# A change to a kernel

A Trainium2 kernel in raw Bass for eight cores. Each change is traced through the code before it is run; then its result is given, and at the end why.

## The reference

~~~python
import jax, jax.numpy as jnp
from jax import lax
import numpy as np
D_MODEL = 1024
BATCH = 8
SEQ = 2048
DEPTH = 4
CHUNK = 64
Q_BLOCK = 128
EPS = 1e-6
NEG_INF = -1e30
FOX_HEADS = 8
FOX_HEAD_DIM = 64
FOX_WIDTH = FOX_HEADS * FOX_HEAD_DIM
CONV_WIDTH = D_MODEL - FOX_WIDTH
CONV_TAPS = 3
FOX_GATE_BIAS_MEAN = 2.0
AB_IN_COLS = 3 * FOX_WIDTH + FOX_HEADS + 3 * CONV_WIDTH
HGRN_HEADS = 8
HGRN_HEAD_DIM = D_MODEL // HGRN_HEADS
HGRN_WIDTH = HGRN_HEADS * HGRN_HEAD_DIM
C_IN_COLS = 4 * HGRN_WIDTH
FFN_HIDDEN = -(-8 * D_MODEL // (3 * 256)) * 256
N_AB_LAYERS = (DEPTH + 1) // 2
N_C_LAYERS = DEPTH // 2
kernel_name = "hybrid_fox_shortconv_hgrn2_trunk"
def rms_norm(x, g):
    xf = x.astype(jnp.float32)
    y = xf * lax.rsqrt(jnp.mean(xf * xf, axis=-1, keepdims=True) + EPS)
    return (y * g.astype(jnp.float32)).astype(x.dtype)
def forgetting_attention(q, k, v, f_logit):
    S = q.shape[1]
    scale = FOX_HEAD_DIM ** -0.5
    c = jnp.cumsum(jax.nn.log_sigmoid(f_logit.astype(jnp.float32)), axis=1)
    c = jnp.transpose(c, (0, 2, 1))
    outs = []
    for blk in range(S // Q_BLOCK):
        q0 = blk * Q_BLOCK
        q1 = q0 + Q_BLOCK
        s = jnp.einsum('bqhd,bkhd->bhqk', q[:, q0:q1], k[:, :q1],
                       preferred_element_type=jnp.float32) * scale
        s = s + c[:, :, q0:q1, None] - c[:, :, None, :q1]
        mask = (q0 + jnp.arange(Q_BLOCK))[:, None] >= jnp.arange(q1)[None, :]
        s = jnp.where(mask, s, NEG_INF)
        p = jax.nn.softmax(s, axis=-1)
        outs.append(jnp.einsum('bhqk,bkhd->bqhd', p.astype(v.dtype), v[:, :q1]))
    return jnp.concatenate(outs, axis=1)
def short_gated_conv(u_b, u_c, u_x, conv_w):
    S = u_x.shape[1]
    z = u_c * u_x
    zp = jnp.pad(z, ((0, 0), (CONV_TAPS - 1, 0), (0, 0)))
    y = conv_w[0] * zp[:, 0:S]
    for j in range(1, CONV_TAPS):
        y = y + conv_w[j] * zp[:, j:j + S]
    return u_b * y
def hgrn2_chunkwise(q, k, v, log_f):
    Bn, S, H, Dk = q.shape
    Dv = v.shape[-1]
    n = S // CHUNK
    def to_chunks(a):
        return jnp.transpose(a.reshape(Bn, n, CHUNK, H, a.shape[-1]), (1, 0, 3, 2, 4))
    qc, kc, vc, gc = to_chunks(q), to_chunks(k), to_chunks(v), to_chunks(log_f)
    causal = jnp.tril(jnp.ones((CHUNK, CHUNK), dtype=bool))
    def step(state, inp):
        qi, ki, vi, gi = inp
        b = jnp.cumsum(gi, axis=2)
        o_inter = jnp.einsum('bhtd,bhde->bhte', qi * jnp.exp(b), state)
        rel = jnp.where(causal[:, :, None], b[:, :, :, None, :] - b[:, :, None, :, :], -jnp.inf)
        a = jnp.einsum('bhtd,bhsd,bhtsd->bhts', qi, ki, jnp.exp(rel))
        o = o_inter + jnp.einsum('bhts,bhse->bhte', a, vi)
        b_last = b[:, :, -1]
        k_dec = ki * jnp.exp(b_last[:, :, None, :] - b)
        state = jnp.exp(b_last)[..., None] * state + jnp.einsum('bhsd,bhse->bhde', k_dec, vi)
        return state, o
    s0 = jnp.zeros((Bn, H, Dk, Dv), jnp.float32)
    _, o = lax.scan(step, s0, (qc, kc, vc, gc))
    return jnp.transpose(o, (1, 0, 3, 2, 4)).reshape(Bn, S, H, Dv)
def fox_conv_layer(h, w_in, f_bias, conv_w, w_out):
    Bn, S, _ = h.shape
    proj = h @ w_in
    cuts = [FOX_WIDTH, 2 * FOX_WIDTH, 3 * FOX_WIDTH, 3 * FOX_WIDTH + FOX_HEADS,
            3 * FOX_WIDTH + FOX_HEADS + CONV_WIDTH, 3 * FOX_WIDTH + FOX_HEADS + 2 * CONV_WIDTH]
    q, k, v, f_logit, u_b, u_c, u_x = jnp.split(proj, cuts, axis=-1)
    heads = lambda a: a.reshape(Bn, S, FOX_HEADS, FOX_HEAD_DIM)
    a_out = forgetting_attention(heads(q), heads(k), heads(v), f_logit + f_bias)
    a_out = a_out.reshape(Bn, S, FOX_WIDTH).astype(h.dtype)
    b_out = short_gated_conv(u_b, u_c, u_x, conv_w).astype(h.dtype)
    return (jnp.concatenate([a_out, b_out], axis=-1) @ w_out).astype(h.dtype)
def hgrn2_layer(h, w_in, lower_bound, head_norm, w_out):
    Bn, S, _ = h.shape
    proj = (h @ w_in).astype(jnp.float32)
    q, f_logit, i_in, g_out = jnp.split(proj, 4, axis=-1)
    f = lower_bound + (1.0 - lower_bound) * jax.nn.sigmoid(f_logit)
    log_f = jnp.log(f)
    k = 1.0 - f
    heads = lambda a: a.reshape(Bn, S, HGRN_HEADS, HGRN_HEAD_DIM)
    o = hgrn2_chunkwise(heads(q), heads(k), heads(i_in), heads(log_f))
    o = o * lax.rsqrt(jnp.mean(o * o, axis=-1, keepdims=True) + EPS)
    o = o * head_norm.astype(jnp.float32).reshape(HGRN_HEADS, HGRN_HEAD_DIM)
    o = o.reshape(Bn, S, HGRN_WIDTH) * jax.nn.silu(g_out)
    return (o.astype(h.dtype) @ w_out).astype(h.dtype)
def swiglu(h, w_in, w_out):
    gate, up = jnp.split(h @ w_in, 2, axis=-1)
    return ((jax.nn.silu(gate) * up) @ w_out).astype(h.dtype)
def setup_inputs(seed: int = 0) -> dict:
    key = jax.random.key(seed)
    ks = jax.random.split(key, 14)
    f32 = jnp.float32
    def w(k, shape, fan_in):
        return jax.random.normal(k, shape, f32) * (fan_in ** -0.5)
    def gain(k, shape):
        return 1.0 + 0.02 * jax.random.normal(k, shape, f32)
    return {
        "x": jax.random.normal(ks[0], (BATCH, SEQ, D_MODEL), f32),
        "norm_mix": gain(ks[1], (DEPTH, D_MODEL)),
        "norm_ffn": gain(ks[2], (DEPTH, D_MODEL)),
        "final_norm": gain(ks[3], (D_MODEL,)),
        "ab_w_in": w(ks[4], (N_AB_LAYERS, D_MODEL, AB_IN_COLS), D_MODEL),
        "fox_f_bias": FOX_GATE_BIAS_MEAN + 0.5 * jax.random.normal(ks[5], (N_AB_LAYERS, FOX_HEADS), f32),
        "conv_w": w(ks[6], (N_AB_LAYERS, CONV_TAPS, CONV_WIDTH), CONV_TAPS),
        "ab_w_out": w(ks[7], (N_AB_LAYERS, D_MODEL, D_MODEL), D_MODEL),
        "c_w_in": w(ks[8], (N_C_LAYERS, D_MODEL, C_IN_COLS), D_MODEL),
        "c_lower_bounds": 0.5 * jax.random.normal(ks[9], (N_C_LAYERS, HGRN_WIDTH), f32),
        "c_head_norm": gain(ks[10], (N_C_LAYERS, HGRN_WIDTH)),
        "c_w_out": w(ks[11], (N_C_LAYERS, HGRN_WIDTH, D_MODEL), HGRN_WIDTH),
        "ffn_w_in": w(ks[12], (DEPTH, D_MODEL, 2 * FFN_HIDDEN), D_MODEL),
        "ffn_w_out": w(ks[13], (DEPTH, FFN_HIDDEN, D_MODEL), FFN_HIDDEN),
    }
def reference(x, norm_mix, norm_ffn, final_norm, ab_w_in, fox_f_bias, conv_w, ab_w_out,
              c_w_in, c_lower_bounds, c_head_norm, c_w_out, ffn_w_in, ffn_w_out):
    lb = jax.nn.softmax(c_lower_bounds.astype(jnp.float32), axis=0)
    lb = jnp.cumsum(lb, axis=0) - lb[0]
    for layer in range(DEPTH):
        h = rms_norm(x, norm_mix[layer])
        j = layer // 2
        if layer % 2 == 0:
            mix = fox_conv_layer(h, ab_w_in[j], fox_f_bias[j], conv_w[j], ab_w_out[j])
        else:
            mix = hgrn2_layer(h, c_w_in[j], lb[j], c_head_norm[j], c_w_out[j])
        x = x + mix.astype(x.dtype)
        h = rms_norm(x, norm_ffn[layer])
        x = x + swiglu(h, ffn_w_in[layer], ffn_w_out[layer]).astype(x.dtype)
    return rms_norm(x, final_norm)
~~~

## The kernel

This version passes the check below. Parts that the changes do not touch are left out, as marked.

~~~python
import contextlib
import numpy as np
import concourse.bass as bass
import concourse.mybir as mybir
from concourse.bass_utils import run_bass_kernel_spmd
F32 = mybir.dt.float32
BF16 = mybir.dt.bfloat16
AF = mybir.ActivationFunctionType
ALU = mybir.AluOpType
S = 2048
D = 1024
NKC = 8
# ... lines 13 to 36 left out
K_ONES = 128
# ... lines 38 to 61 left out
        self.res = list(res)
class Tracker:
# ... lines 64 to 70 left out
    def _wait(self, eng, reads, writes):
# ... lines 72 to 77 left out
        for so, v in deps.items():
            if so is eng and eng.skip_self:
                continue
            if eng.waited.get(so, 0) >= v:
# ... lines 82 to 84 left out
    def op(self, eng, fn, reads=(), writes=()):
        if self.plan:
            return
        self._wait(eng, reads, writes)
        inst = fn()
        eng.cnt += 1
        inst.then_inc(eng.sem, 1)
        for r in reads:
            r.readers[eng] = eng.cnt
        for w in writes:
            w.writers[eng] = eng.cnt
    def dma(self, q, so, fn, reads=(), writes=()):
# ... lines 97 to 99 left out
        inst = fn()
# ... lines 101 to 106 left out
def flat_res(*items):
    out = []
    for it in items:
        if isinstance(it, Res):
            out.append(it)
        elif isinstance(it, Buf):
            out.extend(it.res)
        else:
            for x in it:
                out.extend(flat_res(x))
    return out
def build(layers, final, n_ab, n_c, n_ffn, comps=("mix", "ffn")):
    nc = bass.Bass("TRN2", target_bir_lowering=False)
    es = contextlib.ExitStack()
    T = Tracker()
# ... lines 122 to 140 left out
    with es:
        def sb(name, shape, dt):
            return es.enter_context(nc.sbuf_tensor(name, list(shape), dt))
# ... lines 144 to 150 left out
        hmid = sb("hmid", [128, 16], F32)
        gsc = sb("gsc", [128, 2, 3, 16], F32)
        ps = es.enter_context(nc.psum_tensor("ps", [128, 8, 512], F32))
        psf = ps[:, :, :].rearrange("p b c -> p (b c)")
        PE = Eng(nc, es, "pe", nc.tensor, skip_self=True)
        ACT = Eng(nc, es, "act", nc.scalar)
        DVE = Eng(nc, es, "dve", nc.vector)
# ... lines 158 to 173 left out
        bank = [Res(f"bank{i}") for i in range(8)]
        ring_res = [Res(f"ring{i}") for i in range(RING_BYTES // GRAN)]
        small_res = Res("small")
        deriv_res = Res("deriv")
        cst_res = Res("cst")
        hmid_res = Res("hmid")
# ... lines 180 to 192 left out
        onesb = cst[:, K_ONES:K_ONES + 128]
# ... lines 194 to 198 left out
        class WStream:
# ... lines 200 to 220 left out
            def _pump(self):
                while self.i_issue < len(self.plan):
                    key, src, a, b = self.plan[self.i_issue]
# ... lines 224 to 233 left out
                    dst = ring[:, off // 2:off // 2 + a * b]
                    res = ring_res[off // GRAN:(off + nb) // GRAN]
                    k = i % RING_SEMS
                    T.dma(POOL, ring_sems[k], lambda: nc.gpsimd.dma_start(out=dst, in_=src),
# ... lines 238 to 241 left out
            def get(self, key, src, a, b):
# ... lines 243 to 263 left out
        def proj_fm(w, c0, m, banks):
            for kc in range(NKC):
                def fn():
                    inst = None
                    for tt in range(4):
                        inst = nc.tensor.matmul(ps[0:m, banks[tt], :], lhsT=w.ap[:, kc, c0:c0 + m],
                                                rhs=hT[:, kc, tt * 512:(tt + 1) * 512],
                                                start=(kc == 0), stop=(kc == NKC - 1))
                    return inst
                T.op(PE, fn, reads=flat_res(w, h_res[kc]), writes=[bank[b] for b in banks])
        def proj_tile(w, c0, m, b, t):
            def fn():
                inst = None
                for kc in range(NKC):
                    inst = nc.tensor.matmul(ps[0:m, b, :], lhsT=w.ap[:, kc, c0:c0 + m],
                                            rhs=hT[:, kc, t * 512:(t + 1) * 512],
                                            start=(kc == 0), stop=(kc == NKC - 1))
                return inst
            T.op(PE, fn, reads=flat_res(w, ht_res[t]), writes=[bank[b]])
        class Norm:
# ... lines 284 to 295 left out
            def ss(self, t, c):
# ... lines 297 to 304 left out
                if c == NKC - 1:
                    rs = self.rs[t % 2]
# ... lines 307 to 311 left out
            def apply(self, n=NKC):
                while self.todo and n:
                    n -= 1
                    t, c = self.todo.pop(0)
                    sl = slice(t * 512, (t + 1) * 512)
                    rs = self.rs[t % 2]
                    fin = self.gcol == C_GFIN
                    dst = xT if fin else hT
# ... lines 320 to 325 left out
            def store(self, t, c=0, n=NKC):
                sl = slice(t * 512, (t + 1) * 512)
# ... lines 328 to 330 left out
        class Ready:
            def __init__(self):
                self.left = []
            def need(self, t):
                while self.left and self.left[0][0] <= t:
                    self.left.pop(0)[1]()
            def hint(self):
                if len(self.left) == 1:
                    self.left.pop(0)[1]()
        def first_norm(gcol):
# ... lines 341 to 346 left out
            rd = Ready()
            rd.left = [(t, lambda t=t: tile(t)) for t in range(4)]
            return rd
        class OutProj:
# ... lines 351 to 355 left out
            def step(self, banks):
# ... lines 357 to 360 left out
                cs = slice((dc % 2) * 128, (dc % 2) * 128 + 128)
                nk = self.nk
                parts = [(0, nk)] if dc else [(0, nk - 1), (nk - 1, nk)]
                for j0, j1 in parts:
                    rr = [self.rhs(j, t) for j in range(j0, j1)]
                    def fn():
                        inst = None
                        for j in range(j0, j1):
                            inst = nc.tensor.matmul(ps[:, b, :], lhsT=w.ap[:, j, cs], rhs=rr[j - j0].ap,
                                                    start=(j == 0), stop=(j == nk - 1))
                        return inst
                    T.op(PE, fn, reads=flat_res(w, rr), writes=[bank[b]])
                sl = slice(t * 512, (t + 1) * 512)
# ... lines 374 to 380 left out
            def run(self, banks):
                while self.i < 32:
                    self.step(banks)
                rd = Ready()
                def tail():
                    self.nm.apply()
                    self.nm.ss(3, 6)
                    self.nm.ss(3, 7)
                    self.nm.apply()
                rd.left = [(3, tail)]
                return rd
        def load_wout(units, src):
            out = []
            for dcp in range(4):
                bf = ubuf(units[dcp], 1, shape=("p (a b) -> p a b", dict(a=8)))
                dst = ubuf(units[dcp], 1)
                s_ = src(dcp)
                T.dma(POOL, sem_wo[dcp], lambda: nc.gpsimd.dma_start(out=dst.ap, in_=s_), writes=dst.res)
                out.append(bf)
            return out
        def ffn(gl, fi, rd, gnext):
# ... lines 402 to 405 left out
            for hc in range(NHC):
# ... lines 407 to 437 left out
                if hc == n0 - 1:
                    for dcp in range(4):
                        wo = W.get(("ffn_out", gl, dcp), ffn_out_d[fi, dcp][:, 0:n0 * 256], n0, 256)
                        for dcl in range(2):
                            dc = dcp * 2 + dcl
                            b0 = 4 * dcl
                            for j in range(n0):
                                a = ubuf(j, 1)
                                def fn():
                                    inst = None
                                    for tt in range(4):
                                        inst = nc.tensor.matmul(ps[:, b0 + tt, :], lhsT=wo.ap[:, j, dcl * 128:(dcl + 1) * 128],
                                                                rhs=a.ap[:, tt * 512:(tt + 1) * 512],
                                                                start=(j == 0), stop=(j == n0 - 1))
                                    return inst
# ... lines 453 to 459 left out
        def fox_layer(gl, ai, rd, gnext):
# ... lines 461 to 480 left out
            T.op(ACT, lambda: nc.scalar.activation(out=v4(F0.ap), in_=ps[0:8, 0:4, :], func=AF.Exp,
                                                   scale=-1.0, bias=nfb),
# ... lines 483 to 544 left out
            def pair_fillers(g):
# ... lines 546 to 548 left out
                for which, c0, dst in ((0, 0, qaug), (1, 128, kaug)):
                    for half in range(2):
                        for kc in range(NKC):
                            def fn(kc=kc, half=half, c0=c0):
                                def mm():
                                    inst = None
                                    for t2 in range(2):
                                        tt = half * 2 + t2
                                        inst = nc.tensor.matmul(ps[:, 5 + t2, :], lhsT=watt.ap[:, kc, c0:c0 + 128],
                                                                rhs=hT[:, kc, tt * 512:(tt + 1) * 512],
                                                                start=(kc == 0), stop=(kc == NKC - 1))
                                    return inst
                                T.op(PE, mm, reads=flat_res(watt, h_res[kc]), writes=bank[5:7])
                            fl.append(fn)
                        for hh in range(2):
                            def fe(hh=hh, half=half, which=which, dst=dst):
                                o = dst[s2 + hh].ap[0:64, half * 1024:(half + 1) * 1024].rearrange("p (a b) -> p a b", a=2)
                                i_ = ps[hh * 64:hh * 64 + 64, 5:7, :]
                                if which == 0:
                                    T.op(DVE, lambda: nc.vector.tensor_scalar(out=o, in0=i_, scalar1=0.125, scalar2=None,
                                                                              op0=ALU.mult),
                                         reads=bank[5:7], writes=dst[s2 + hh].res)
                                else:
                                    T.op(DVE, lambda: nc.vector.tensor_copy(out=o, in_=i_),
                                         reads=bank[5:7], writes=dst[s2 + hh].res)
                            fl.append(fe)
                for qd in range(4):
                    for t4 in range(4):
                        def fv(qd=qd, t4=t4):
# ... lines 578 to 586 left out
                            T.op(PE, mm, reads=flat_res(watt, h_res), writes=[bank[7]])
                        fl.append(fv)
                    for hh in range(2):
# ... lines 590 to 594 left out
                        fl.append(fve)
                for hh in range(2):
# ... lines 597 to 604 left out
                    fl.append(fr)
                fl.append(lambda: W.release(watt))
                return fl
            steps = []
            for qt in range(4):
                for j in range(4 * qt + 4):
                    r = j - 4 * qt
                    steps.append((qt, j, 128 * r if r > 0 else 0, r >= 0))
            for f in pair_fillers(0):
                f()
            for g in range(4):
# ... lines 616 to 618 left out
                for hh in range(2):
# ... lines 620 to 622 left out
                    def emit_s(si):
                        qt, j, off, diag = steps[si]
                        sbk = sbanks[si % 3]
                        def fn():
                            inst = nc.tensor.matmul(ps[:, sbk, off:512], lhsT=kaug[i].ap[0:70, j * 128:(j + 1) * 128],
                                                    rhs=qaug[i].ap[0:70, qt * 512 + off:(qt + 1) * 512],
                                                    start=True, stop=(not diag))
                            if diag:
                                inst = nc.tensor.matmul(ps[:, sbk, off:off + 128], lhsT=ident, rhs=maskneg,
                                                        start=False, stop=True)
                            return inst
                        T.op(PE, fn, reads=flat_res(kaug[i], qaug[i], cst_res), writes=[bank[sbk]])
                    def emit_norm(qt):
                        ob = 3 + qt % 2
                        T.op(ACT, lambda: nc.scalar.activation(out=rb.ap, in_=ps[64:128, ob, :], func=AF.Ln),
                             reads=[bank[ob]], writes=rb.res)
                        T.op(ACT, lambda: nc.scalar.activation(out=rb.ap, in_=rb.ap, func=AF.Exp, scale=-1.0),
                             reads=rb.res, writes=rb.res)
                        T.op(DVE, lambda: nc.vector.tensor_tensor(
                            out=aout[h // 2].ap[(h % 2) * 64:(h % 2) * 64 + 64, qt * 512:(qt + 1) * 512],
                            in0=ps[0:64, ob, :], in1=rb.ap, op=ALU.mult),
                            reads=flat_res(bank[ob], rb), writes=aout[h // 2].res)
                    emit_s(0)
                    emit_s(1)
                    for si, (qt, j, off, diag) in enumerate(steps):
# ... lines 648 to 651 left out
                        ob = 3 + qt % 2
                        T.op(ACT, lambda: nc.scalar.activation(out=pt.ap[:, off:512], in_=ps[:, sbk, off:512],
                                                               func=AF.Exp),
# ... lines 655 to 657 left out
                        T.op(PE, lambda: nc.tensor.matmul(ps[:, ob, off:512], lhsT=vaug[i].ap[:, j, :],
                                                          rhs=pt.ap[:, off:512], start=(j == 0), stop=(j == 4 * qt + 3)),
                             reads=flat_res(pt, vaug[i]), writes=[bank[ob]])
# ... lines 661 to 663 left out
                        if j == 4 * qt + 3:
                            deferred.append((2, qt))
                    for _, q in deferred:
                        emit_norm(q)
                for f in fillers:
                    f()
            rhs = lambda j, t: abuf((17 + j if j < 4 else 9 + j) * 4096 + t * 1024, 1024)
            op = OutProj(wout, 8, rhs, gnext, [6, 7], 8)
            return op.run([0, 1, 2, 3, 4, 5])
        def hgrn_layer(gl, ci, rd, gnext):
            gj = gl // 2
# ... lines 675 to 682 stand in the diff
            AB, BB, CB = [abuf(o, 8 * KB, F32) for o in (AB0, BB0, CB0)]
            CB3 = CB.ap.rearrange("p (c t) -> p c t", t=128)
            QT = lambda h, q: quarter(QT0, (4 * h + q) % 6)
            G = lambda h, q: quarter(G0, (4 * h + q) % 6)
            KT = lambda q: quarter(KT0, q)
            VO = lambda h, q: quarter(VO0 + h * 4096, q)
            OT = [ubuf(h, 1) for h in range(8)]
            Wb = [abuf(W0 + i * 512, 512, F32) for i in range(4)]
            SB = [abuf(SB0 + i * 256, 256) for i in range(8)]
            b7bf = psf[:, 7 * 512:7 * 512 + 256].bitcast(BF16)
            pend = []
            nbank = [0]
            def pump(fl):
                if fl:
                    mm, evac = fl.pop(0)
                    b = nbank[0] % 3
                    nbank[0] += 1
                    mm(b)
                    pend.append((evac, b))
                    if len(pend) > 1:
                        e, eb = pend.pop(0)
                        e(eb)
            def flush():
                while pend:
                    e, eb = pend.pop(0)
                    e(eb)
            def proj_items(key, src, h, evac):
                w = W.get((key, gl, h), src, NKC, 128)
                fl = []
                for q in range(4):
                    def mm(b, q=q):
                        def fn():
                            inst = None
                            for kc in range(NKC):
                                inst = nc.tensor.matmul(ps[:, b, :], lhsT=w.ap[:, kc, :],
                                                        rhs=hT[:, kc, q * 512:(q + 1) * 512],
                                                        start=(kc == 0), stop=(kc == NKC - 1))
                            return inst
                        T.op(PE, fn, reads=flat_res(w, h_res), writes=[bank[b]])
                        if q == 3:
                            W.release(w)
                    fl.append((mm, lambda b, q=q: evac(b, q)))
                return fl
            def f_items(h):
                def evac(b, q):
                    dst = quarter(AB0, q, 1, F32)
                    T.op(ACT, lambda: nc.scalar.activation(out=dst.ap, in_=ps[:, b, :], func=AF.Sigmoid),
                         reads=[bank[b]], writes=dst.res)
                return proj_items("c_f", c_f_d[ci, h], h, evac)
            def g_items(h):
                def evac(b, q):
                    dst = G(h, q)
                    T.op(ACT, lambda: nc.scalar.activation(out=dst.ap, in_=ps[:, b, :], func=AF.Silu),
                         reads=[bank[b]], writes=dst.res)
                return proj_items("c_g", c_g_d[ci, h], h, evac)
            def q_items(h):
                noml = deriv[:, DV_NOML + gj * 8 + h:DV_NOML + gj * 8 + h + 1]
                def evac(b, q):
                    dst = QT(h, q)
                    e = quarter(BB0, q, 1, F32)
                    T.op(DVE, lambda: nc.vector.scalar_tensor_tensor(out=dst.ap, in0=ps[:, b, :], scalar=noml,
                                                                     in1=e.ap, op0=ALU.mult, op1=ALU.mult),
                         reads=flat_res(bank[b], e, deriv_res), writes=dst.res)
                return proj_items("c_q", c_q_d[ci, h], h, evac)
            def v_items(pair, part, parts):
                n = 8 // parts
                w = W.get(("c_v", gl, pair, part), c_v_d[ci, pair], NKC, 256)
                fl = []
                for i in range(n):
                    t2 = part * n + i
                    def mm(b, t2=t2, i=i):
                        def fn():
                            inst = None
                            for k in range(2):
                                o = ps[:, b, :].rearrange("p (a k e) -> p a k e", a=2, k=2)[:, :, k, :]
                                tt = 2 * t2 + k
                                for kc in range(NKC):
                                    inst = nc.tensor.matmul(o, lhsT=hT[:, kc, tt * 128:(tt + 1) * 128],
                                                            rhs=w.ap[:, kc, :].rearrange("p (a e) -> p a e", a=2),
                                                            start=(kc == 0), stop=(kc == NKC - 1))
                            return inst
                        T.op(PE, fn, reads=flat_res(w, h_res), writes=[bank[b]])
                        if i == n - 1:
                            W.release(w)
                    def evac(b, t2=t2):
                        o = Uf[:, 2 * pair * 2048:(2 * pair + 2) * 2048].rearrange("p (a x) -> p a x", a=2)[
                            :, :, t2 * 256:(t2 + 1) * 256]
                        res = [r for a in range(2) for r in abuf((2 * pair + a) * 4096 + t2 * 512, 512).res]
                        T.op(ACT, lambda: nc.scalar.copy(out=o, in_=ps[:, b, :].rearrange("p (a x) -> p a x", a=2)),
# ... lines 772 to 782 stand in the diff
                init = 0.0 if half == 0 else CB.ap[:, 1023:1024]
# ... lines 784 to 811 stand in the diff
                                                                 op0=ALU.add, op1=ALU.mult),
# ... lines 813 to 819 stand in the diff
                    in1=gsc[:, h % 2, 0, 4 * q:4 * q + n].rearrange("p (c o) -> p c o", o=1).broadcast_to([128, n, 128]),
# ... lines 821 to 827 stand in the diff
                    for i in range(n):
                        inst = nc.tensor.transpose(b7bf[:, i * 128:(i + 1) * 128], ke.ap[:, i * 128:(i + 1) * 128], ident)
                    return inst
                T.op(PE, fnt, reads=flat_res(ke, cst_res), writes=[bank[7]])
                def fna():
                    inst = None
                    for i in range(4):
                        c0 = i * 128
                        nc.tensor.matmul(ps[0:64, 5, c0:c0 + 128], lhsT=kt.ap[:, c0:c0 + 64],
                                         rhs=qt.ap[:, c0:c0 + 128], start=True, stop=True)
                        inst = nc.tensor.matmul(ps[64:128, 5, c0 + 64:c0 + 128], lhsT=kt.ap[:, c0 + 64:c0 + 128],
# ... lines 839 to 845 stand in the diff
                T.op(DVE, lambda: nc.vector.tensor_tensor(
                    out=v4(dm.ap), in0=v4(ps[:, 5, :]),
# ... lines 848 to 854 stand in the diff
                    for i in range(n):
                        inst = nc.tensor.matmul(ps[:, 6, i * 128:(i + 1) * 128], lhsT=kd.ap[:, i * 128:(i + 1) * 128],
                                                rhs=v.ap[:, i * 128:(i + 1) * 128], start=True, stop=True)
                    return inst
                T.op(PE, fn, reads=flat_res(kd, v), writes=[bank[6]])
                for i in range(n):
                    c = 4 * q + i
                    u = ps[:, 6, i * 128:(i + 1) * 128]
                    sn, sp = Wb[c % 4], Wb[(c - 1) % 4]
                    gr = gsc_res[h % 2]
                    if c == 0:
                        T.op(DVE, lambda: nc.vector.tensor_copy(out=sn.ap, in_=u), reads=[bank[6]], writes=sn.res)
                    else:
                        b12 = gsc[:, h % 2, 2, c - 1:c]
                        T.op(DVE, lambda: nc.vector.scalar_tensor_tensor(out=sn.ap, in0=sp.ap, scalar=b12, in1=u,
                                                                         op0=ALU.mult, op1=ALU.add),
                             reads=flat_res(sp, gr, bank[6]), writes=sn.res)
                    b1 = gsc[:, h % 2, 1, c:c + 1]
                    sbn = SB[(c + 1) % 8]
                    T.op(ACT, lambda: nc.scalar.activation(out=sbn.ap, in_=sn.ap, func=AF.Copy, scale=b1),
# ... lines 875 to 1027 stand in the diff
            T.dma(SP, sem_misc, lambda: nc.sync.dma_start(out=small[:, :], in_=small_d[:, :]), writes=[small_res])
            T.dma(POOL, sem_cst, lambda: nc.gpsimd.dma_start(out=cst[:, :], in_=const_d[:, :]), writes=[cst_res])
            for t in range(4):
                for k in range(2):
                    T.dma(SP, sem_xc[2 * t + k], lambda: nc.sync.dma_start(
                        out=xT[:, 4 * k:4 * k + 4, t * 512:(t + 1) * 512],
                        in_=xT_d[k * 512:(k + 1) * 512, t * 512:(t + 1) * 512].rearrange("(a p) s -> p a s", p=128)),
                        writes=[x_res[c][t] for c in range(4 * k, 4 * k + 4)])
            T.op(DVE, lambda: nc.vector.memset(deriv[:, :], 0.0), writes=[deriv_res])
            T.op(DVE, lambda: nc.vector.memset(deriv[:, NDERIV - 1:NDERIV], EPS), writes=[deriv_res])
            T.op(DVE, lambda: nc.vector.memset(deriv[:, NDERIV - 2:NDERIV - 1], 1.0), writes=[deriv_res])
            T.op(DVE, lambda: nc.vector.tensor_tensor(out=deriv[:, DV_LB + 8:DV_LB + 16], in0=small[:, C_CLB + 8:C_CLB + 16],
                                                      in1=small[:, C_CLB:C_CLB + 8], op=ALU.subtract),
                 reads=[small_res, deriv_res], writes=[deriv_res])
            T.op(ACT, lambda: nc.scalar.activation(out=deriv[:, DV_LB + 8:DV_LB + 16], in_=deriv[:, DV_LB + 8:DV_LB + 16],
                                                   func=AF.Sigmoid),
                 reads=[deriv_res], writes=[deriv_res])
            T.op(DVE, lambda: nc.vector.tensor_scalar(out=deriv[:, DV_OML:DV_OML + 16], in0=deriv[:, DV_LB:DV_LB + 16],
                                                      scalar1=-1.0, scalar2=1.0, op0=ALU.mult, op1=ALU.add),
                 reads=[deriv_res], writes=[deriv_res])
            T.op(DVE, lambda: nc.vector.tensor_scalar(out=deriv[:, DV_NOML:DV_NOML + 16], in0=deriv[:, DV_LB:DV_LB + 16],
                                                      scalar1=1.0, scalar2=-1.0, op0=ALU.mult, op1=ALU.add),
                 reads=[deriv_res], writes=[deriv_res])
            T.op(DVE, lambda: nc.vector.tensor_scalar(out=deriv[:, DV_NFB:DV_NFB + 2], in0=small[:, C_FBIAS:C_FBIAS + 2],
                                                      scalar1=-1.0, scalar2=None, op0=ALU.mult),
                 reads=[small_res, deriv_res], writes=[deriv_res])
        def body():
            stages = []
            for (gl, mi, fi) in layers:
                if "mix" in comps:
                    stages.append((hgrn_layer if gl % 2 else fox_layer, gl, mi, C_GMIX + gl * 8))
                if "ffn" in comps:
                    stages.append((ffn, gl, fi, C_GFFN + gl * 8))
            gnext = [s[3] for s in stages[1:]] + [C_GFIN if final else None]
            rd = first_norm(stages[0][3])
            for (fn, gl, i, _), gn in zip(stages, gnext):
                rd = fn(gl, i, rd, gn)
            rd.need(3)
            if not T.plan:
                nc.sync.wait_ge(sem_out.sem, sem_out.cnt)
        T.plan = True
        body()
        T.plan = False
# ... lines 1071 to 1074 left out
def _consts():
# ... lines 1076 to 1083 left out
    c[:, K_SCAN:K_SCAN + 1024] = np.broadcast_to((tt % 128) != 64, (128, 1024))
# ... lines 1085 to 1122 left out
def run_layers(xT_list, inp, wts, layer_ids, final, comps=("mix", "ffn")):
# ... lines 1124 to 1128 left out
    for i, l in enumerate(layer_ids):
        if l % 2 == 0:
            layers.append((l, ia, i)); ia += 1
# ... lines 1132 to 1148 left out
    res = run_bass_kernel_spmd(nc, in_maps, core_ids=list(range(NCORES)))
# ... lines 1150 to 1157 left out
~~~

## The check

Each version is built for the chip and then run in the instruction-level simulator with its race detector on. The run must end, and the outputs must be finite and agree with the reference within bounds. A version can fail by a data race, a semaphore race, a deadlock, NaN or inf, wrong values, a read of memory that it has not written, or a refusal by the build. The simulator fills memory that was never written with NaN and refuses most reads of bytes that still belong to an earlier tile.

## Change 1, to the kernel above

~~~diff
--- before.py
+++ after.py
@@ -675,8 +675,8 @@
             KB = 1024
             VO0, AB0, BB0, CB0 = 0, 32 * KB, 40 * KB, 48 * KB
             QT0, KT0, G0 = 56 * KB, 62 * KB, 66 * KB
-            KD0, DM0, W0, SB0 = 72 * KB, 74 * KB, 76 * KB, 78 * KB
-            O20, RS0, KE0 = 80 * KB, 82 * KB, 86 * KB
+            KD0, O20, DM0, W0, SB0 = 72 * KB, 73 * KB, 74 * KB, 76 * KB, 78 * KB
+            RS0, OG0, KE0 = 80 * KB, 82 * KB, 86 * KB
             def quarter(base, q, n=1, dt=BF16):
                 sz = 1024 if dt == BF16 else 2048
                 return abuf(base + q * sz, n * sz, dt)
@@ -772,11 +772,12 @@
                              reads=[bank[b]], writes=res)
                     fl.append((mm, evac))
                 return fl
-            def prep_ln(h):
+            def prep_ln(h, half):
                 lb = deriv[:, DV_LB + gj * 8 + h:DV_LB + gj * 8 + h + 1]
                 oml = deriv[:, DV_OML + gj * 8 + h:DV_OML + gj * 8 + h + 1]
-                T.op(ACT, lambda: nc.scalar.activation(out=BB.ap, in_=AB.ap, func=AF.Ln, scale=oml, bias=lb),
-                     reads=flat_res(AB, deriv_res), writes=BB.res)
+                src, dst = quarter(AB0, 2 * half, 2, F32), quarter(BB0, 2 * half, 2, F32)
+                T.op(ACT, lambda: nc.scalar.activation(out=dst.ap, in_=src.ap, func=AF.Ln, scale=oml, bias=lb),
+                     reads=flat_res(src, deriv_res), writes=dst.res)
             def prep_scan(half):
                 src = quarter(BB0, 2 * half, 2, F32)
                 dst = quarter(CB0, 2 * half, 2, F32)
@@ -784,28 +785,33 @@
                 T.op(DVE, lambda: nc.vector.tensor_tensor_scan(out=dst.ap, data0=scanmask, data1=src.ap, initial=init,
                                                                op0=ALU.mult, op1=ALU.add),
                      reads=flat_res(src, cst_res, [] if half == 0 else quarter(CB0, 1, 1, F32)), writes=dst.res)
-            def prep_mid(h):
+            def prep_mid(h, half):
                 hx = gsc[:, h % 2, :, :]
-                T.op(DVE, lambda: nc.vector.tensor_copy(out=hmid[:, :], in_=CB3[:, :, 63]), reads=CB.res,
+                cb = quarter(CB0, 2 * half, 2, F32)
+                cs = slice(8 * half, 8 * half + 8)
+                T.op(DVE, lambda: nc.vector.tensor_copy(out=hmid[:, cs], in_=CB3[:, cs, 63]), reads=cb.res,
                      writes=[hmid_res])
-                T.op(DVE, lambda: nc.vector.tensor_copy(out=hx[:, 0, :], in_=CB3[:, :, 127]), reads=CB.res,
+                T.op(DVE, lambda: nc.vector.tensor_copy(out=hx[:, 0, cs], in_=CB3[:, cs, 127]), reads=cb.res,
                      writes=[gsc_res[h % 2]])
+                T.op(DVE, lambda: nc.vector.tensor_tensor(
+                    out=CB3[:, cs, 0:64], in0=CB3[:, cs, 0:64],
+                    in1=hmid[:, cs].rearrange("p (c o) -> p c o", o=1).broadcast_to([128, 8, 64]), op=ALU.subtract),
+                    reads=flat_res(cb, hmid_res), writes=cb.res)
+            def prep_gsc(h):
+                hx = gsc[:, h % 2, :, :]
                 T.op(DVE, lambda: nc.vector.tensor_tensor(out=hx[:, 1, 0:15], in0=hmid[:, 1:16], in1=hx[:, 0, 0:15],
                                                           op=ALU.subtract),
                      reads=[hmid_res, gsc_res[h % 2]], writes=[gsc_res[h % 2]])
-                T.op(DVE, lambda: nc.vector.tensor_tensor(
-                    out=CB3[:, :, 0:64], in0=CB3[:, :, 0:64],
-                    in1=hmid[:, :].rearrange("p (c o) -> p c o", o=1).broadcast_to([128, 16, 64]), op=ALU.subtract),
-                    reads=flat_res(CB, hmid_res), writes=CB.res)
                 T.op(DVE, lambda: nc.vector.tensor_tensor(out=hx[:, 2, 0:15], in0=hx[:, 0, 1:16], in1=hx[:, 1, 0:15],
                                                           op=ALU.add),
                      reads=[gsc_res[h % 2]], writes=[gsc_res[h % 2]])
                 T.op(ACT, lambda: nc.scalar.activation(out=hx[:, :, 0:15], in_=hx[:, :, 0:15], func=AF.Exp),
                      reads=[gsc_res[h % 2]], writes=[gsc_res[h % 2]])
-            def prep_exp():
-                T.op(ACT, lambda: nc.scalar.activation(out=BB.ap, in_=CB.ap, func=AF.Exp), reads=CB.res, writes=BB.res)
-                T.op(ACT, lambda: nc.scalar.activation(out=CB.ap, in_=CB.ap, func=AF.Exp, scale=-1.0),
-                     reads=CB.res, writes=CB.res)
+            def prep_exp(half):
+                src, dst = quarter(CB0, 2 * half, 2, F32), quarter(BB0, 2 * half, 2, F32)
+                T.op(ACT, lambda: nc.scalar.activation(out=dst.ap, in_=src.ap, func=AF.Exp), reads=src.res, writes=dst.res)
+                T.op(ACT, lambda: nc.scalar.activation(out=src.ap, in_=src.ap, func=AF.Exp, scale=-1.0),
+                     reads=src.res, writes=src.res)
             def prep_k(q):
                 a, e, dst = quarter(AB0, q, 1, F32), quarter(CB0, q, 1, F32), KT(q)
                 T.op(DVE, lambda: nc.vector.scalar_tensor_tensor(out=dst.ap, in0=a.ap, scalar=-1.0, in1=e.ap,
@@ -813,7 +819,7 @@
                      reads=flat_res(a, e), writes=dst.res)
             def b_ke(h, q):
                 n = 4 if q < 3 else 3
-                kt, ke = KT(q), quarter(KE0, q % 2)
+                kt, ke = KT(q), quarter(KE0, 0)
                 T.op(DVE, lambda: nc.vector.tensor_tensor(
                     out=ke.ap[:, 0:n * 128].rearrange("p (a c) -> p a c", a=n),
                     in0=kt.ap[:, 0:n * 128].rearrange("p (a c) -> p a c", a=n),
@@ -821,7 +827,7 @@
                     op=ALU.mult),
                     reads=flat_res(kt, gsc_res[h % 2]), writes=ke.res)
             def b_ta(h, q):
-                kt, qt, ke = KT(q), QT(h, q), quarter(KE0, q % 2)
+                kt, qt, ke = KT(q), QT(h, q), quarter(KE0, 0)
                 n = 4 if q < 3 else 3
                 def fnt():
                     inst = None
@@ -839,7 +845,7 @@
                                                 rhs=qt.ap[:, c0 + 64:c0 + 128], start=True, stop=True)
                     return inst
                 T.op(PE, fna, reads=flat_res(kt, qt), writes=[bank[5]])
-                kd = quarter(KD0, q % 2)
+                kd = quarter(KD0, 0)
                 dm = quarter(DM0, q % 2)
                 T.op(DVE, lambda: nc.vector.tensor_copy(out=kd.ap[:, 0:n * 128], in_=b7bf[:, 0:n * 128]),
                      reads=[bank[7]], writes=kd.res)
@@ -848,7 +854,7 @@
                     in1=cmask.rearrange("p (o c) -> p o c", o=1).broadcast_to([128, 4, 128]), op=ALU.mult),
                     reads=flat_res(bank[5], cst_res), writes=dm.res)
             def b_u(h, q):
-                kd, v = quarter(KD0, q % 2), VO(h, q)
+                kd, v = quarter(KD0, 0), VO(h, q)
                 n = 4 if q < 3 else 3
                 def fn():
                     inst = None
@@ -875,153 +881,107 @@
                          reads=flat_res(sn, gr), writes=sbn.res)
             def b_pvi(h, q):
                 dm, v, qt = quarter(DM0, q % 2), VO(h, q), QT(h, q)
-                ob = 3 + q % 2
                 for i in range(4):
                     c = 4 * q + i
                     sl = slice(i * 128, (i + 1) * 128)
                     def fn():
-                        inst = nc.tensor.matmul(ps[:, ob, sl], lhsT=v.ap[:, sl], rhs=dm.ap[:, sl],
+                        inst = nc.tensor.matmul(ps[:, 3, sl], lhsT=v.ap[:, sl], rhs=dm.ap[:, sl],
                                                 start=True, stop=(c == 0))
                         if c > 0:
-                            inst = nc.tensor.matmul(ps[:, ob, sl], lhsT=SB[c % 8].ap, rhs=qt.ap[:, sl],
+                            inst = nc.tensor.matmul(ps[:, 3, sl], lhsT=SB[c % 8].ap, rhs=qt.ap[:, sl],
                                                     start=False, stop=True)
                         return inst
-                    T.op(PE, fn, reads=flat_res(dm, v, qt, SB[c % 8] if c > 0 else []), writes=[bank[ob]])
-                o2 = quarter(O20, q % 2)
-                T.op(ACT, lambda: nc.scalar.activation(out=o2.ap, in_=ps[:, ob, :], func=AF.Square),
-                     reads=[bank[ob]], writes=o2.res)
+                    T.op(PE, fn, reads=flat_res(dm, v, qt, SB[c % 8] if c > 0 else []), writes=[bank[3]])
+                o2, og, g = quarter(O20, 0), quarter(OG0, q % 2, 1, F32), G(h, q)
+                T.op(ACT, lambda: nc.scalar.activation(out=o2.ap, in_=ps[:, 3, :], func=AF.Square),
+                     reads=[bank[3]], writes=o2.res)
+                T.op(DVE, lambda: nc.vector.tensor_tensor(out=og.ap, in0=ps[:, 3, :], in1=g.ap, op=ALU.mult),
+                     reads=flat_res(bank[3], g, o2), writes=og.res)
             def b_ss(h, q):
-                o2 = quarter(O20, q % 2)
-                T.op(PE, lambda: nc.tensor.matmul(ps[:, 7, :], lhsT=onesb, rhs=o2.ap, start=True, stop=True),
-                     reads=flat_res(o2, cst_res), writes=[bank[7]])
+                o2 = quarter(O20, 0)
+                T.op(PE, lambda: nc.tensor.matmul(ps[:, 4, :], lhsT=onesb, rhs=o2.ap, start=True, stop=True),
+                     reads=flat_res(o2, cst_res), writes=[bank[4]])
             def b_norm(h, q):
                 hn = small[:, C_HNORM + gj * 8 + h:C_HNORM + gj * 8 + h + 1]
-                rs, g, ot = quarter(RS0, q % 2, 1, F32), G(h, q), VO(h, q)
-                tb = rs
-                ob = 3 + q % 2
-                T.op(ACT, lambda: nc.scalar.activation(out=rs.ap, in_=ps[:, 7, :], func=AF.Ln, scale=1.0 / 128,
+                rs, og, ot = quarter(RS0, 0, 1, F32), quarter(OG0, q % 2, 1, F32), VO(h, q)
+                T.op(ACT, lambda: nc.scalar.activation(out=rs.ap, in_=ps[:, 4, :], func=AF.Ln, scale=1.0 / 128,
                                                        bias=eps_ap),
-                     reads=flat_res(bank[7], deriv_res), writes=rs.res)
+                     reads=flat_res(bank[4], deriv_res), writes=rs.res)
                 T.op(ACT, lambda: nc.scalar.activation(out=rs.ap, in_=rs.ap, func=AF.Exp, scale=-0.5),
                      reads=rs.res, writes=rs.res)
-                T.op(DVE, lambda: nc.vector.scalar_tensor_tensor(out=tb.ap, in0=ps[:, ob, :], scalar=hn, in1=rs.ap,
+                T.op(DVE, lambda: nc.vector.scalar_tensor_tensor(out=ot.ap, in0=og.ap, scalar=hn, in1=rs.ap,
                                                                  op0=ALU.mult, op1=ALU.mult),
-                     reads=flat_res(bank[ob], rs, small_res), writes=tb.res)
-                T.op(DVE, lambda: nc.vector.tensor_tensor(out=ot.ap, in0=tb.ap, in1=g.ap, op=ALU.mult),
-                     reads=flat_res(tb, g), writes=ot.res)
-            def fill(fl):
+                     reads=flat_res(og, rs, small_res), writes=ot.res)
+            T.op(DVE, lambda: nc.vector.memset(ps[64:128, 5, :], 0.0), writes=[bank[5]])
+            at = {}
+            def put(P, fn, *args):
+                at.setdefault(P, []).append((fn, args))
+            for n in range(8):
+                P0 = 16 * n
+                d = 4 if n == 0 else 0
+                if n > 1:
+                    put(P0 + 8, b_norm, n - 2, 3)
+                put(P0 + 8 - d, prep_ln, n, 0)
+                put(P0 + 8 - d, prep_ln, n, 1)
+                put(P0 + 9 - d, prep_scan, 0)
+                put(P0 + 10 - d, prep_scan, 1)
+                put(P0 + 10 - d, prep_mid, n, 0)
+                put(P0 + 11 - d, prep_exp, 0)
+                put(P0 + 12 - d, prep_mid, n, 1)
+                put(P0 + 12 - d, prep_exp, 1)
+                put(P0 + 13 - d, prep_gsc, n)
+                for q in range(4):
+                    put(P0 + 13 + q, prep_k, q)
+            for n in range(8):
+                P0 = 16 * n
+                for q in range(4):
+                    put(P0 + 16 + 4 * q, b_ke, n, q)
+                    put(P0 + 17 + 4 * q, b_ta, n, q)
+                    put(P0 + 19 + 4 * q, b_u, n, q)
+                    put(P0 + 22 + 4 * q, b_pvi, n, q)
+                    late = 1 if q == 0 and n > 0 else 0
+                    put(P0 + 24 + 4 * q + late, b_ss, n, q)
+                    if q < 3 or n > 5:
+                        put(P0 + 24 + 4 * q + late, b_norm, n, q)
+            def slot(P, fl):
                 if fl:
                     pump(fl)
-                elif op is not None:
-                    op.step([0, 1])
+                for fn, args in at.get(P, []):
+                    fn(*args)
+            f, g, v = f_items(0), g_items(0), v_items(0, 0, 1)
+            for k, fl in enumerate((f, f, f, g, g, g, f, g)):
+                if k < 3:
+                    rd.need(k)
+                if k == 6:
+                    rd.need(3)
+                slot(k - 4, fl)
+                if k == 0:
+                    rd.hint()
+            for k in range(8):
+                slot(4 + k, v)
+            fl = q_items(0)
+            for k in range(4):
+                slot(12 + k, fl)
+            for n in range(1, 8):
+                for k, src in enumerate((f_items, g_items, None, q_items)):
+                    if src is not None:
+                        fl = src(n)
+                    elif n < 7:
+                        fl = v_items((n + 1) // 2, (n + 1) % 2, 2)
+                    else:
+                        fl = []
+                    for i in range(4):
+                        slot(16 * n + 4 * k + i, fl)
+            flush()
             op = None
-            T.op(DVE, lambda: nc.vector.memset(ps[64:128, 5, :], 0.0), writes=[bank[5]])
-            fl = f_items(0)
-            fv = v_items(0, 0, 1)
-            rd.need(0)
-            pump(fl)
-            rd.hint()
-            rd.need(1)
-            pump(fl)
-            rd.need(2)
-            pump(fl)
-            for _ in range(4):
-                pump(fv)
-            rd.need(3)
-            pump(fl)
-            pump(fv)
-            prep_ln(0)
-            prep_scan(0)
-            prep_scan(1)
-            prep_mid(0)
-            for _ in range(3):
-                pump(fv)
-            prep_exp()
-            fl = q_items(0) + g_items(0)
-            for i in range(8):
-                pump(fl)
-                if i < 4:
-                    prep_k(i)
-            for h in range(8):
-                nxt = h + 1 if h < 7 else None
-                fl = f_items(nxt) if nxt else []
-                if not nxt:
+            for P in range(128, 149):
+                if P == 129:
                     op = OutProj(load_wout([8, 9, 10, 11], lambda dcp: c_out_d[ci, dcp]), 8,
                                  lambda j, t: VO(j, t), gnext, [2], 12)
-                if h > 0:
-                    b_pvi(h - 1, 3)
-                b_ke(h, 0)
-                b_ta(h, 0)
-                b_ke(h, 1)
-                pump(fl)
-                pump(fl)
-                b_u(h, 0)
-                pump(fl)
-                pump(fl)
-                b_pvi(h, 0)
-                if h < 6:
-                    fl = v_items(1 + h // 2, h % 2, 2)
-                if h > 0:
-                    b_ss(h - 1, 3)
-                pump(fl)
-                if h == 6 or h == 7:
-                    flush()
-                if nxt:
-                    prep_ln(nxt)
-                    prep_scan(0)
-                if h > 0:
-                    b_norm(h - 1, 3)
-                b_ta(h, 1)
-                b_ke(h, 2)
-                b_ss(h, 0)
-                pump(fl)
-                b_norm(h, 0)
-                b_u(h, 1)
-                if nxt:
-                    prep_scan(1)
-                fill(fl)
-                if nxt:
-                    prep_mid(nxt)
-                fill(fl)
-                if nxt:
-                    flush()
-                    prep_exp()
-                    fl = q_items(nxt)
-                b_pvi(h, 1)
-                fill(fl)
-                b_ta(h, 2)
-                b_ke(h, 3)
-                b_ss(h, 1)
-                fill(fl)
-                b_u(h, 2)
-                if nxt:
-                    prep_k(0)
-                b_norm(h, 1)
-                fill(fl)
-                if nxt:
-                    prep_k(1)
-                fill(fl)
-                b_pvi(h, 2)
-                if nxt:
-                    fl = g_items(nxt)
-                b_ta(h, 3)
-                if nxt:
-                    prep_k(2)
-                b_ss(h, 2)
-                b_norm(h, 2)
-                fill(fl)
-                b_u(h, 3)
-                if nxt:
-                    prep_k(3)
-                fill(fl)
-                fill(fl)
-                fill(fl)
-                if not nxt:
-                    b_pvi(h, 3)
-                    b_ss(h, 3)
-                    b_norm(h, 3)
-            flush()
-            return op.run([0, 1, 3, 4, 5, 6])
+                if P > 136:
+                    op.step([0, 1])
+                slot(P, [])
+            return op.run([0, 1, 5, 6, 7])
         eps_ap = deriv[:, NDERIV - 1:NDERIV]
         one_ap = deriv[:, NDERIV - 2:NDERIV - 1]
         def setup():
~~~

### Trace

1. Hunks in order.
- Offsets: KD and O2 shrink to 1 KiB each (72 and 73 KB), RS is 80-82 KB, OG is 82-86 KB, KE is at 86 KB.
- `prep_ln`, `prep_mid` and `prep_exp` are split by half (AB, BB, CB); `prep_gsc` is separated out (hmid, gsc).
- `b_ke`, `b_ta` and `b_u` use a single KE and a single KD.
- `b_pvi` uses bank 3 only and now also multiplies by G into OG. `b_ss` moves to bank 4. `b_norm` reads bank 4 and OG and writes VO.
- The hand-written head loop becomes a slot table `at`, with projection streams pumped per slot and `op.step` in slots 137-148. The final banks are [0, 1, 5, 6, 7].

2. Space. KD 72-73, O2 73-74, DM 74-76, W 76-78, SB 78-80, RS 80-82, OG 82-86 (two of 2048 B) and KE 86-87 are disjoint. The old KE reached 88 KB, so the extent does not grow.

3. Preparation by halves. Does `prep_scan(1)` still find its initial value? It reads `CB.ap[:, 1023:1024]`, which is chunk 7, column 127. `prep_mid(n, 0)` alters columns 0:64 only, and it is put after scan 1 in the same slot P0+10. `prep_exp(0)`, which overwrites CB in place, comes at P0+11. `prep_gsc` at P0+13 has both halves of hmid and of hx[0]. For n=0 everything but `prep_k` moves 4 slots earlier: f is pumped at slots -4, -3, -2 and 2, its last evacuation comes with the g pump at slot 3, and `prep_ln` runs at 4. This closes.

4. AB, KT and BB reuse.
- `prep_k(3)` of head n-1 is at 16n, and the AB quarter 3 evacuation of head n is at 16n+4.
- KT(3) is read by `b_ta(n-1,3)` at 16n+13 and rewritten at 16n+16.
- BB exponentials are ready at 16n+12, q evacuations run at 16n+13 to 16n+16, and the next `prep_ln` is at 16n+24.

All are in the right order.

5. QT ring, `(4 * h + q) % 6`. Writing QT(n,q) destroys flat index 4n+q-6. q=0 and q=1 hit (n-2,2) and (n-2,3), last read by 16n+2. q=2 hits (n-1,0), read by `b_pvi` at 16n+6 and written at 16n+15. q=3 hits (n-1,1), read at 16n+10 and written at 16n+16. This holds.

6. G ring, also six slots: `G = lambda h, q: quarter(G0, (4 * h + q) % 6)`. Its writer is the `g_items` evacuation. Its reader is now `b_pvi`, through `in1=g.ap`. `pump` runs `mm(b)`, appends, and pops one evacuation when `len(pend) > 1`, so an evacuation runs one pump later. For head n, g is pumped at 16n+4 to 16n+7, which puts the evacuations at 16n+5, +6, +7 and +8.
- G(n,0) replaces G(n-2,2), read at 16n-2. Fine.
- G(n,1) replaces G(n-2,3), read at 16n+2, written at 16n+6. Fine.
- G(n,2) replaces G(n-1,0), read at 16n+6, written at 16n+7. Fine by one slot.
- G(n,3) replaces G(n-1,1). Is it read before 16n+8? `put(P0 + 22 + 4 * q, b_pvi, n, q)` gives 16(n-1)+22+4 = 16n+10. The write comes first.

7. Step 6 with numbers, n=1. G(0,1) is slot 1. G(1,3) is 7 % 6 = 1, the same 1024 bytes at 67 KB. g is pumped at slots 20, 21, 22 and 23. At slot 24 the first v pump, `v_items(1, 0, 2)`, pops the evacuation of g quarter 3, and ACT writes silu of head 1, tokens 1536-2047, into slot 1. At slot 26 `b_pvi(0, 1)` multiplies head 0's output for tokens 512-1023 by that slot. Nothing rewrites slot 1 in between. `T.op` makes the later-emitted read wait for the write, so there is no race, only the wrong gate. A middle trip, n=4: G(4,3) is 19 % 6 = 1 and G(3,1) is 13 % 6 = 1; write at 72, read at 74. For n=7 the v list is empty, so the evacuation waits until slot 124, after the read at 122. Heads 0 to 5 therefore get a foreign gate in quarter 1.

8. Single KE, KD and O2. KE is written at 16+4q and read at 17+4q. KD is written at 17+4q and read at 19+4q. O2 is written at 22+4q and read at 24+4q or one later; the next write is at 26+4q. These close.

9. OG by parity. `b_pvi(n,3)` writes at 16n+34 and the deferred `b_norm` reads at 16n+40; the next same-parity write is `b_pvi(n+1,1)` at 16n+42. Bank 4: `b_ss(n,3)` is at 16n+36, its norm at 16n+40, and `b_ss(n+1,0)` at 16n+41 because of `late`. Good.

10. Bank 3 is read by ACT and by DVE. The Trainium skill says two engines on one PSUM bank and quadrant collide, two reads included. The DVE multiply lists `o2` among its reads, so it waits for the ACT square that writes o2. The next PE write waits on both recorded readers. New operands: one PSUM and one SBUF input for the multiply, SBUF only for the final `scalar_tensor_tensor`. Legal.

11. SB and DM. `b_u(n+1,0)` at 16n+35 rewrites SB 1-4, and `b_pvi(n,3)` read slots 4-7 at 16n+34. DM is rewritten at 25+4q after the read at 22+4q. Both close. V for pair 1 finishes at slot 44, before `b_u(2,0)` at 51.

12. Output projection. `if P > 136: op.step([0, 1])` stands before `slot(P, [])`. `b_norm(7,0)` is put at 112+24+1 = 137. The head of `step` is left out, but `tail` finishing with tile 3, parts 6 and 7, points to tile order, so the first step reads `VO(7, 0)` in slot 137 while it still holds v. The norm is emitted afterwards. That gives a second stale operand for dc=0, tile 0. Tile 1 starts at slot 145 after its norm at 140. The weights go into units 8-11 (AB, BB) at 129, after `prep_k(7,3)` at 128.

13. Weighing. No unordered access, no unwritten read and no illegal operand appears. The overwritten bytes are finite silu values and the gate multiplies finite outputs, so no NaN follows. The gate overwrite in steps 6 and 7 is fixed by emission order and certain on every schedule. It replaces the gate of a quarter of the tokens in six of eight heads in each hgrn layer, far beyond rounding. The early projection step is the second, smaller fault of the same kind. The forecast is a run that ends cleanly with wrong values.

Verdict before the run: it gives wrong values (chance of passing: 3 in 100).

### Result

The version gave wrong values.

~~~text
output 0 (8, 2048, 1024): relative error 3.532e-01 (under 2e-2 is asked for); farthest at (4, 620, 24): 2.0045197010040283 for -1.7527743577957153
~~~

## Trying a fix

Steps 6, 7 and 12 found this. Token 620 of the message's (4, 620, 24) lies in quarter 1, the one whose gate `G(h, 1)` is overwritten. A repair owes that gate a slot until `b_pvi` reads it, and step 12's `VO(7, 0)` its norm before `op.step`.

~~~diff
--- before.py
+++ after.py
@@ -676,5 +676,5 @@
             VO0, AB0, BB0, CB0 = 0, 32 * KB, 40 * KB, 48 * KB
             QT0, KT0, G0 = 56 * KB, 62 * KB, 66 * KB
-            KD0, O20, DM0, W0, SB0 = 72 * KB, 73 * KB, 74 * KB, 76 * KB, 78 * KB
+            KD0, O20, DM0, W0, SB0 = 87 * KB, 73 * KB, 74 * KB, 76 * KB, 78 * KB
             RS0, OG0, KE0 = 80 * KB, 82 * KB, 86 * KB
             def quarter(base, q, n=1, dt=BF16):
@@ -684,5 +684,5 @@
             CB3 = CB.ap.rearrange("p (c t) -> p c t", t=128)
             QT = lambda h, q: quarter(QT0, (4 * h + q) % 6)
-            G = lambda h, q: quarter(G0, (4 * h + q) % 6)
+            G = lambda h, q: quarter(G0, (4 * h + q) % 7)
             KT = lambda q: quarter(KT0, q)
             VO = lambda h, q: quarter(VO0 + h * 4096, q)
@@ -979,7 +979,7 @@
                     op = OutProj(load_wout([8, 9, 10, 11], lambda dcp: c_out_d[ci, dcp]), 8,
                                  lambda j, t: VO(j, t), gnext, [2], 12)
+                slot(P, [])
                 if P > 136:
                     op.step([0, 1])
-                slot(P, [])
             return op.run([0, 1, 5, 6, 7])
         eps_ap = deriv[:, NDERIV - 1:NDERIV]
~~~

With seven G slots, G(n,3) replaces G(n-1,0), read at 16n+6 before the write at 16n+8; G(n,2) replaces G(n-2,3), read at 16n+2. G fills 66-73 KB and KD takes 87-88 KB, inside the old KE's extent. Slot 137 now norms `VO(7, 0)` before the first step, and tile 1 follows at 145 after its norm at 140. The remaining risk is the left-out head of `step`, whose tile order is only likely. Chance of passing: 91 in 100.

The patched version passed the check.

The run confirms that the three hunks together give right values; none was tested alone, and the patched version was not run on a chip. The `% 7` hunk cures the gate fault, and the first hunk frees its seventh slot by moving KD. That gives up the KiB at 87 KB, and each `op.step` is now emitted behind its slot's other work. The tile order that the third hunk serves is a guess at the left-out head of `step`. By the slot numbers, pumping `g_items` after `v_items` would also mend the gate; that was not run.

## Why change 1 failed

A ring slot may be refilled only after the old tile's last read has been emitted. The rule comes from `T.op`: it orders accesses as they are emitted and cannot tell that a read belonged before the write.

The ring had 6 slots in the kernel before the change too. There `b_norm(h, 1)` stood before `fl = g_items(nxt)`, and that order protected it.

The second rule is that a projection step must be emitted after the norm of the tile that it reads. Before the change `b_norm(h, 0)` stood ahead of the first `fill` that could reach `op.step`. How much of the error came from this was not run alone.

Both faults are in program order, so a chip that keeps the tracked order would read the same stale or overwritten bytes.

The trace in hindsight. The forecast of the trace was right. Steps 6 and 7 decided it: "16(n-1)+22+4 = 16n+10. The write comes first." Step 12 inferred tile order from `tail` because the head of `step` is left out; the passing run fits that order but does not prove it. Step 10's claim that the next PE write waits on both readers rests partly on the left-out body of `_wait`. The patched version keeps what steps 8 to 11 examined, apart from the place of KD, so under this check those doubts are settled.

To carry over. When a reschedule moves the read of a ring buffer later or its refill earlier, recompute for every slot of the ring the emission slot of the old tile's last read against the delayed evacuation that overwrites it. A tracker that orders accesses as emitted will not catch a swap.
